# A change to a kernel

A Trainium2 kernel in raw Bass. Each change is traced through the code before it is run; then its result is given, and at the end why.

## The inputs

From the reference program:

~~~python
D_MODEL = 1024
BATCH = 1
SEQ = 1024
DEPTH = 1
GRID_W = 64
N_MIXERS = 3
HEAD_DIM = 64
D_FF = 4 * D_MODEL
D_PLE = 256
NA_HEADS = D_MODEL // HEAD_DIM
NA_KH_MAX = 8
NA_KW = 16
GQA_HEADS = D_MODEL // HEAD_DIM
GQA_KV_HEADS = GQA_HEADS // 4
GQA_GROUP = GQA_HEADS // GQA_KV_HEADS
Q_BLOCK = 128
ROPE_THETA = 10000.0
ML_HEADS = 8
ML_DV = D_MODEL // ML_HEADS
ML_DQK = ML_DV // 2
ML_CHUNK = 64
N_A = (DEPTH + N_MIXERS - 1) // N_MIXERS
N_B = (DEPTH + N_MIXERS - 2) // N_MIXERS
N_C = DEPTH // N_MIXERS
DN_ALPHA = (2 * DEPTH) ** 0.25
DN_BETA = (8 * DEPTH) ** -0.25
EPS = 1e-6
kernel_name = 'hybrid_natten_gqa_mlstm_encoder'
~~~

The reference program's inputs, by name, type and shape:

~~~text
x: float32 [1, 1024, 1024]
p: float32 [1, 1, 1024, 256]
na_w_qkv: float32 [1, 1024, 3072]
na_rpb: float32 [1, 16, 15, 31]
na_w_o: float32 [1, 1024, 1024]
gq_w_qkv: float32 [0, 1024, 1536]
gq_q_norm: float32 [0, 64]
gq_k_norm: float32 [0, 64]
gq_w_o: float32 [0, 1024, 1024]
ml_w_in: float32 [0, 1024, 3104]
ml_b_gates: float32 [0, 32]
ml_norm_g: float32 [0, 1024]
ml_w_o: float32 [0, 1024, 1024]
ln1_g: float32 [1, 1024]
ln1_b: float32 [1, 1024]
w_ff1: float32 [1, 1024, 4096]
w_ff2: float32 [1, 4096, 1024]
ln2_g: float32 [1, 1024]
ln2_b: float32 [1, 1024]
w_ple_gate: float32 [1, 1024, 1024]
w_ple_proj: float32 [1, 256, 1024]
~~~

## The kernel

This version passes the check below. Parts that the changes do not touch are left out, as marked.

~~~python
from contextlib import ExitStack
import numpy as np
import concourse.bass as bass
from concourse import mybir
P = 128
D = 1024
T = 1024
HEAD = 64
HEADS = D // HEAD
PAIRS = HEADS // 2
GRID_W = 64
ROWS = T // GRID_W
KH, KW = 8, 16
GC = 8
GROUPS = T // P
KC = D // P
HALF = 512
DR, DC = 2 * KH - 1, 2 * KW - 1
# ... lines 19 to 24 stand in the diff
F32 = mybir.dt.float32
F32R = mybir.dt.float32r
ALU = mybir.AluOpType
ACT = mybir.ActivationFunctionType
V_, K_, Q_ = range(3)
W_COLUMN = {V_: 2 * D, K_: D, Q_: 0}
PASSES = ((0, 0), (0, 1), (1, 0))
UNITS = 2 * GROUPS
STEPS = UNITS + 4
GROUP_MMS = KC * len(PASSES)
FILL = 6 * GROUP_MMS
# ... lines 36 to 41 stand in the diff
    out = []
    for d in blocks_of(g):
        if out and (g + d) % 4:
            out[-1][1] += 1
# ... lines 46 to 59 left out
def build_program(nc, x, p, w_qkv, rpb, w_o, ln1_g, ln1_b, w_ff1, w_ff2, ln2_g, ln2_b, w_gate, w_proj, mask, out):
    with ExitStack() as ctx:
        S = Shared()
        S.raw = ctx.enter_context(nc.sbuf_tensor("weight_raw", [P, 4, D], F32))
        S.ident = ctx.enter_context(nc.sbuf_tensor("identity", [P, P], F32))
        S.act = [ctx.enter_context(nc.sbuf_tensor(f"act_T_{n}", [P, KC, T], F32R)) for n in ("hi", "lo")]
        S.ps = [ctx.enter_context(nc.psum_tensor(f"bank{i}", [P, HALF], F32)) for i in range(8)]
        S.oT = nc.dram_tensor("attention_T", [PAIRS, P, T], F32).ap()
        S.rpb_rows = nc.dram_tensor("rpb_rows", [GC, HEADS, DR, 3 * GC], F32).ap()
        S.rpb_stored = ctx.enter_context(nc.semaphore("rpb_rows_stored"))
# ... lines 70 to 82 stand in the diff
    return bass.AP(w_qkv.tensor, w_qkv.offset + W_COLUMN[kind] + offset, [[3 * D, P], [P * 3 * D, KC], [1, P]])
def transpose_input(nc, S, x, w_qkv, rpb):
    with ExitStack() as ctx:
        xin = ctx.enter_context(nc.sbuf_tensor("x_tokens", [P, GROUPS, D], F32))
# ... lines 87 to 95 left out
        def _(sp):
            for g in range(GROUPS):
                sp.dma_start(xin[:, g, :], token_tile(x, g)).then_inc(x_in[g], 16)
                if g in (1, 3, 5):
                    kind = g // 2
                    sp.dma_start(S.raw[:, kind, :].rearrange("p (k n) -> p k n", k=KC),
                                 qkv_chunk(w_qkv, kind, 0)).then_inc(S.raw_in[kind], 16)
# ... lines 103 to 106 left out
        def _(pool):
            nc.gpsimd.memset(S.ident[:, :], 0.0).then_inc(zeroed, 1)
# ... lines 109 to 123 left out
        def dest(part, g, q):
            return S.act[part][:, 4 * q:4 * q + 4, g * P:(g + 1) * P]
        def tile(n):
            return S.ps[n % 8][:, :].rearrange("p (i t) -> p i t", i=4)
        @block.scalar
        def _(act):
            for n, (g, q) in enumerate(tiles):
                act.wait_ge(turned, n + 1)
                nc.scalar.activation(dest(0, g, q), tile(n), ACT.Copy).then_inc(hi_done, 1)
            for kind in (V_, K_):
                act.wait_ge(S.raw_in[kind], 16)
                nc.scalar.activation(S.w[0][:, kind, :, :], S.raw[:, kind, :].rearrange("p (k n) -> p k n", k=KC),
                                     ACT.Copy).then_inc(S.w_hi, 1)
        @block.vector
        def _(dve):
            for n, (g, q) in enumerate(tiles):
                dve.wait_ge(hi_done, n + 1)
                nc.vector.tensor_tensor(dest(1, g, q), tile(n), dest(0, g, q).bitcast(F32),
                                        ALU.subtract).then_inc(lo_done, 1)
            for kind in (V_, K_):
                dve.wait_ge(S.w_hi, kind + 1)
                nc.vector.tensor_tensor(S.w[1][:, kind, :, :], S.raw[:, kind, :].rearrange("p (k n) -> p k n", k=KC),
                                        S.w[0][:, kind, :, :].bitcast(F32), ALU.subtract).then_inc(S.w_lo, 1)
# ... lines 147 to 153 stand in the diff
        def sem(name):
            return ctx.enter_context(nc.semaphore(name))
        q_st = sb("q_hi_lo", [P, 2, 2, T], F32R)
        k_st = [sb(f"k_{n}_twice", [P, 2, 2, T], F32R) for n in ("hi", "lo")]
        v_T = sb("v_T", [P, T])
# ... lines 159 to 170 left out
        o_low = sb("out_low_part", [P, 2, HALF])
        o_st = sb("out_T", [P, T])
        proj_full = sem("proj_full")
# ... lines 174 to 188 left out
        turned = sem("tile_turned")
        turned_hi = sem("tile_hi_done")
        turned_lo = sem("tile_lo_done")
        pv_done = sem("pv_done")
# ... lines 193 to 202 stand in the diff
            return bass.AP(base.tensor, base.offset, [list(base.ap[0]), [NB - P, count], [1, P]])
        def pairs_loop(eng, body):
            with eng.Fori(0, PAIRS // 2 - 1) as it:
                for par in range(2):
                    body(2 * it + par, par, True, True)
            body(PAIRS - 2, 0, True, False)
            body(PAIRS - 1, 1, False, False)
        @block.sync
        def _(sp):
            def value(v):
                return in_register(sp, v)
            def load_w(kind, offset):
                sp.dma_start(S.raw[:, kind, :].rearrange("p (k n) -> p k n", k=KC),
                             qkv_chunk(w_qkv, kind, offset)).then_inc(S.raw_in[kind], 16)
            def load_bias(h, offset, built):
                built = value(built)
                for qr in range(ROWS):
                    r0 = min(max(qr - KH // 2, 0), ROWS - KH)
                    start = value(offset + (r0 - qr + KH - 1) * 3 * GC)
# ... lines 222 to 226 left out
            def k_twice(par, jn):
                written = value(6 * jn + (4 + 2))
                for h in range(2):
                    own, other = slice(HEAD * h, HEAD * (h + 1)), slice(HEAD * (1 - h), HEAD * (2 - h))
                    for part in range(2):
                        if h == 0 and part == 0:
                            sp.wait_ge(proj_free, written)
                        sp.dma_start(k_st[part][other, par, h, :].bitcast(F32),
                                     k_st[part][own, par, h, :].bitcast(F32)).then_inc(k_doubled, 16)
            sp.sem_inc(out_stored, 16)
            sp.dma_start(col_mask[:, :], mask).then_inc(mask_loaded, 16)
# ... lines 238 to 242 left out
            for kind in range(3):
                sp.wait_ge(w_hi, kind + 1)
                sp.wait_ge(w_lo, kind + 1)
# ... lines 246 to 249 left out
            def body(j, par, more, loads):
                if loads:
                    column = value(j * P + 2 * P)
                    for kind in range(3):
                        split = value(3 * j + (3 + kind + 1))
                        sp.wait_ge(w_hi, split)
                        sp.wait_ge(w_lo, split)
                        load_w(kind, column)
# ... lines 258 to 272 stand in the diff
            nc.gpsimd.memset(bias_in[:, :, :, :], MASKED).then_inc(bias_reset, 1)
            pool.wait_ge(mask_loaded, 16)
            def split(slot, kind, count):
                pool.wait_ge(w_hi, count)
                nc.gpsimd.tensor_tensor(w[1][:, slot, :, :], S.raw[:, kind, :].rearrange("p (k n) -> p k n", k=KC),
                                        w[0][:, slot, :, :].bitcast(F32), ALU.subtract).then_inc(w_lo, 1)
            def build_bias(h, loads):
                pool.wait_ge(bias_loaded[h], loads)
# ... lines 281 to 288 left out
            split(0, Q_, 3)
            split(1, V_, 4)
            def body(j, par, more, loads):
                if more:
                    split((par + 1 + K_) % 2, K_, 3 * j + (3 + K_ + 1))
                    split((par + 1 + Q_) % 2, Q_, 3 * j + (3 + Q_ + 1))
                    pool.wait_ge(score_done, UNITS * j + (GROUPS + 2))
                    build_bias(0, 16 * ROWS * j + 2 * 16 * ROWS)
                if loads:
                    split(par % 2, V_, 3 * j + (6 + V_ + 1))
# ... lines 299 to 304 stand in the diff
            def split(slot, kind, loads):
                act.wait_ge(S.raw_in[kind], loads)
                nc.scalar.activation(w[0][:, slot, :, :], S.raw[:, kind, :].rearrange("p (k n) -> p k n", k=KC),
                                     ACT.Copy).then_inc(w_hi, 1)
            def evac(par, jn, gi):
# ... lines 310 to 312 left out
                act.wait_ge(proj_full, 6 * jn + (gi + 1))
                dst = q_st if kind == Q_ else k_st[0]
                for h in range(2):
                    rows = slice(HEAD * h, HEAD * (h + 1))
                    nc.scalar.activation(dst[rows, par, h, t * HALF:(t + 1) * HALF], proj_ps[gi % 2][rows, :],
                                         ACT.Copy, scale=Q_SCALE if kind == Q_ else 1.0).then_inc(proj_hi, 1)
            def turned_v(par, jn, t):
                act.wait_ge(v_turned, 2 * jn + (t + 1))
                nc.scalar.activation(v_cat[:, par, 4 * t:4 * t + 4, :, 0, :],
                                     proj_ps[t][:, :].rearrange("p (g h d) -> p g h d", g=4, h=2),
                                     ACT.Copy).then_inc(v_hi, 1)
            def turned_tile(j, u):
# ... lines 325 to 327 left out
                for first, count in runs_of(g):
                    at = first - blocks_of(g)[0]
                    last = nc.scalar.activation(pT_part(pT[0], g, first, count),
                                                tile_ps[u % 2][:, at * P:(at + count) * P].rearrange(
                                                    "p (b q) -> p b q", b=count), ACT.Copy)
# ... lines 333 to 338 left out
                                     bias=nmax[:, u % 4:u % 4 + 1],
                                     accum_out=total[:, u % 4:u % 4 + 1]).then_inc(exp_done, 1)
            def out_low(j, h, b):
# ... lines 342 to 347 stand in the diff
            for t in range(2):
                turned_v(0, 0, t)
            for gi in (2, 3):
                evac(0, 0, gi)
            split(1, V_, 32)
            for gi in (4, 5):
                evac(0, 0, gi)
            def body(j, par, more, loads):
                for s in range(STEPS + 1):
# ... lines 357 to 360 left out
                    if more and s in EVAC_STEP[2:]:
                        evac(1 - par, j + 1, EVAC_STEP.index(s))
                    if more and s - 1 in V_TURN_STEP:
                        turned_v(1 - par, j + 1, V_TURN_STEP.index(s - 1))
# ... lines 365 to 370 stand in the diff
                    if s == EVAC_STEP[1] + 2:
                        act.wait_ge(proj_full, 6 * j + (6 + 2))
                        split((par + 1 + Q_) % 2, Q_, 16 * j + 32)
                    if loads and s == EVAC_STEP[3] + 4:
                        act.wait_ge(proj_full, 6 * j + (6 + 4))
                        split(par % 2, V_, 16 * j + 48)
            pairs_loop(act, body)
        @block.vector
        def _(dve):
            def evac(par, jn, gi):
                kind, t = gi // 2, gi % 2
                cols = slice(t * HALF, (t + 1) * HALF)
                src = proj_ps[gi % 2]
                if kind == V_:
                    dve.wait_ge(proj_full, 6 * jn + (gi + 1))
                    nc.vector.tensor_copy(v_T[:, cols], src[:, :]).then_inc(proj_free, 1)
                    return
                dve.wait_ge(proj_hi, 8 * jn + (2 * (gi - 2) + 2))
                low, high = slice(0, HEAD), slice(HEAD, P)
                if kind == Q_:
                    for own, other, h in ((low, high, 0), (high, low, 1)):
                        last = nc.vector.scalar_tensor_tensor(
                            out=q_st[other, par, h, cols], in0=src[own, :], scalar=Q_SCALE,
# ... lines 394 to 400 left out
            def turned_v(par, jn, t):
                dve.wait_ge(v_hi, 2 * jn + (t + 1))
                dst = v_cat[:, par, 4 * t:4 * t + 4, :, :, :]
                nc.vector.tensor_tensor(dst[:, :, :, 1, :], proj_ps[t][:, :].rearrange("p (g h d) -> p g h d", g=4, h=2),
                                        dst[:, :, :, 0, :].bitcast(F32), ALU.subtract).then_inc(v_lo, 1)
# ... lines 406 to 430 left out
            def normalise(j, u):
# ... lines 432 to 435 left out
                nc.vector.tensor_scalar(prob[:, u % 4, 0:n], prob[:, u % 4, 0:n], recip[:, u % 4:u % 4 + 1], None,
                                        ALU.mult).then_inc(prob_ready, 1)
            def out_sum(j, h, b):
# ... lines 439 to 441 left out
                nc.vector.tensor_tensor(o_st[HEAD * h:HEAD * (h + 1), b * HALF:(b + 1) * HALF],
# ... lines 443 to 451 left out
            def body(j, par, more, loads):
                for s in range(STEPS + 1):
                    if 1 <= s <= UNITS:
                        normalise(j, s - 1)
                    if more and s in EVAC_STEP[0:2]:
                        evac(1 - par, j + 1, EVAC_STEP.index(s))
# ... lines 458 to 461 left out
                    if more and s - 1 in V_TURN_STEP:
                        turned_v(1 - par, j + 1, V_TURN_STEP.index(s - 1))
                    if s < UNITS:
# ... lines 465 to 470 stand in the diff
            def project(par, jn, first, last):
                for m in range(first, last):
                    gi, i = divmod(m, GROUP_MMS)
                    kind, t = gi // 2, gi % 2
                    k, (wp, ap) = i // len(PASSES), PASSES[i % len(PASSES)]
                    if i == 0:
                        if t == 0:
                            pe.wait_ge(w_lo, 3 * jn + (kind + 1))
# ... lines 479 to 481 left out
                    mm = nc.tensor.matmul(proj_ps[gi % 2][:, :], w[wp][:, (par + kind) % 2, k, :],
                                          S.act[ap][:, k, t * HALF:(t + 1) * HALF],
                                          start=(i == 0), stop=(i == GROUP_MMS - 1))
                    if i == GROUP_MMS - 1:
                        mm.then_inc(proj_full, 1)
            def turn_v(jn, t):
                pe.wait_ge(proj_free, 6 * jn + (t + 1 + 2))
                for i in range(4):
                    mm = nc.tensor.transpose(proj_ps[t][:, i * P:(i + 1) * P],
                                             v_T[:, t * HALF + i * P:t * HALF + (i + 1) * P], S.ident[:, :])
                mm.then_inc(v_turned, 1)
            def turn_p(j, u):
                pe.wait_ge(prob_ready, UNITS * j + (u + 1))
                pe.wait_ge(turned_lo, UNITS * j + (u + 1))
                for i in range(len(blocks_of(u % GROUPS))):
                    mm = nc.tensor.transpose(tile_ps[u % 2][:, i * P:(i + 1) * P],
                                             prob[:, u % 4, i * P:(i + 1) * P], S.ident[:, :])
                mm.then_inc(turned, 1)
            def scores(par, j, u):
                h, g = u // GROUPS, u % GROUPS
                keys = blocks_of(g)
                cols = slice((g + keys[0]) * P, (g + keys[-1] + 1) * P)
# ... lines 504 to 507 left out
                for part in range(2):
                    mm = nc.tensor.matmul(score_ps[u % 2][:, 0:P * len(keys)], q_st[:, par, h, g * P:(g + 1) * P],
                                          k_st[part][:, par, h, cols], start=(part == 0), stop=(part == 1))
                mm.then_inc(score_full, 1)
            def weigh_v(par, j, h, k):
# ... lines 513 to 521 left out
                for b in range(2):
# ... lines 523 to 525 left out
                    for part in range(2):
                        at = mine[0] - (k - 1)
                        mm = nc.tensor.matmul(
                            out_ps[b][:, (mine[0] - 4 * b) * P:(mine[-1] + 1 - 4 * b) * P],
                            v_cat[:, par, k, h, :, :].rearrange("p a d -> p (a d)"),
                            pT[part][:, k % 4, at * P:(at + len(mine)) * P],
# ... lines 532 to 537 stand in the diff
                turn_v(0, t)
            project(0, 0, 2 * GROUP_MMS, FILL)
            def body(j, par, more, loads):
# ... lines 541 to 546 stand in the diff
                        turn_p(j, s - 2)
                    for h, k in pv_units_at(s):
# ... lines 549 to 554 stand in the diff
    src = bass.AP(a.tensor, a.offset + row * width + column, [[width, P], [P * width, rows], [1, cols]])
    return sp.dma_start(S.raw[:, slot, :].rearrange("p (k n) -> p k n", k=rows), src)
def broadcast_row(a):
    return bass.AP(a.tensor, a.offset, [[0, P], [1, D]])
LN_STEPS = 6
def layer_norm_start(nc, dve, row, stats, mv, chain, at):
    for h in range(2):
        nc.vector.bn_stats(stats[:, h, :], row[:, h * HALF:(h + 1) * HALF]).then_inc(chain, 1)
# ... lines 563 to 567 left out
def layer_norm_finish(nc, dve, row, mv, gain, shift, chain, at, deviation, count):
    nc.vector.scalar_tensor_tensor(out=row, in0=row, scalar=mv[:, 0:1], in1=gain, op0=ALU.subtract, op1=ALU.mult)\
# ... lines 570 to 573 left out
    return nc.vector.scalar_tensor_tensor(out=row, in0=row, scalar=mv[:, 4:5], in1=shift, op0=ALU.mult, op1=ALU.add)
def output_projection(nc, S, x, w_o, ln_g, ln_b, w_gate):
    with ExitStack() as ctx:
        def sb(name, shape, dt=F32):
            return ctx.enter_context(nc.sbuf_tensor(name, shape, dt))
        def sem(name):
            return ctx.enter_context(nc.semaphore(name))
# ... lines 581 to 613 left out
        def _(sp):
            def value(v):
                return in_register(sp, v)
            def load(t, par):
                place, split, read = value(t * P), value(t + 1), value(2 * t + 2)
                place_x = value(t * (GC * D))
                sp.wait_ge(o_lo, split)
# ... lines 621 to 628 left out
            for n in range(4, KC):
                sp.wait_ge(wo_lo, n - 3)
                load_rows(sp, S, n % 4, w_o, n * P).then_inc(S.wo_in[n % 4], 16)
            sp.dma_start(gain[:, :], broadcast_row(ln_g)).then_inc(ln_in, 16)
            sp.dma_start(shift[:, :], broadcast_row(ln_b)).then_inc(ln_in, 16)
            def store(t, par):
                place, ready = value(t * (P * D)), value(t + 1)
                sp.wait_ge(x1_ready, ready)
                sp.dma_start(bass.AP(S.x1.tensor, place, [[D, P], [1, D]]), x1[:, par, :]).then_inc(x1_stored[par], 16)
# ... lines 638 to 653 left out
        def _(pool):
            pool.sem_inc(o_lo, 2)
            def split(t, par):
                pool.wait_ge(o_hi, t + 1)
                nc.gpsimd.tensor_tensor(o_part[1][:, par, :, :], o_raw[:, par, :, :],
                                        o_part[0][:, par, :, :].bitcast(F32), ALU.subtract).then_inc(o_lo, 1)
# ... lines 660 to 665 left out
        def _(act):
            def split(t, par, nth):
                act.wait_ge(o_in[par], 16 * nth + 16)
                act.wait_ge(y_full, 2 * t + 2)
                nc.scalar.activation(o_part[0][:, par, :, :], o_raw[:, par, :, :], ACT.Copy).then_inc(o_hi, 1)
            def turned_tile(t, par):
                for q in range(2):
                    act.wait_ge(turned, 2 * t + (q + 1))
                    nc.scalar.activation(S.act[0][:, 4 * q:4 * q + 4, bass.ds(t * P, P)], x1_T_tile(par, q),
                                         ACT.Copy).then_inc(turned_hi, 1)
            for n in range(KC):
                if n == 3:
                    split(0, 0, 0)
                act.wait_ge(S.wo_in[n % 4], 16 * (n // 4 + 1))
                nc.scalar.activation(wo[0][:, n, :], S.raw[:, n % 4, :], ACT.Copy).then_inc(wo_hi, 1)
# ... lines 681 to 691 left out
        def _(dve):
            for credit, n in ((y_free, 4), (turned_lo, 4)):
                dve.sem_inc(credit, n)
            for n in range(KC):
                dve.wait_ge(wo_hi, n + 1)
                nc.vector.tensor_tensor(wo[1][:, n, :], S.raw[:, n % 4, :], wo[0][:, n, :].bitcast(F32),
                                        ALU.subtract).then_inc(wo_lo, 1)
            dve.wait_ge(ln_in, 32)
            def body(t, par, nth):
# ... lines 701 to 703 left out
                for h in range(2):
                    cols = slice(h * HALF, (h + 1) * HALF)
# ... lines 706 to 717 left out
            def turned_tile(t, par):
                for q in range(2):
                    dve.wait_ge(turned_hi, 2 * t + (q + 1))
                    nc.vector.tensor_tensor(S.act[1][:, 4 * q:4 * q + 4, bass.ds(t * P, P)], x1_T_tile(par, q),
                                            S.act[0][:, 4 * q:4 * q + 4, bass.ds(t * P, P)].bitcast(F32),
                                            ALU.subtract).then_inc(turned_lo, 1)
            tiles_loop(dve, body)
        @block.tensor
        def _(pe):
            pe.sem_inc(y_full, 4)
            def turn(t, par):
                pe.wait_ge(x1_ready, t + 1)
                for q in range(2):
                    pe.wait_ge(turned_lo, 2 * t + (q + 1))
                    for i in range(4):
                        k = 4 * q + i
                        mm = nc.tensor.transpose(S.ps[4 + 2 * par + q][:, i * P:(i + 1) * P],
                                                 x1[:, par, k * P:(k + 1) * P], S.ident[:, :])
                    mm.then_inc(turned, 1)
            def body(t, par, nth):
# ... lines 738 to 741 left out
                for k in range(KC):
                    if first:
                        pe.wait_ge(wo_lo, k + 1)
                    for h in range(2):
                        for n, (wp, ap) in enumerate(PASSES):
                            mm = nc.tensor.matmul(S.ps[2 * par + h][:, :], o_part[ap][:, par, k, :],
                                                  wo[wp][:, k, h * HALF:(h + 1) * HALF],
                                                  start=(k == 0 and n == 0), stop=(k == KC - 1 and n == 2))
                        if k == KC - 1:
                            mm.then_inc(y_full, 1)
                if not first:
                    turn(t - 1, 1 - par)
                if isinstance(t, int) and t == GROUPS - 1:
                    turn(t, par)
# ... lines 756 to 765 stand in the diff
        def sem(name):
            return ctx.enter_context(nc.semaphore(name))
        y = sb("y", [P, GROUPS, D])
        hid = [sb(f"hidden_T_{n}", [P, BLOCK_CHUNKS, T], F32R) for n in ("hi", "lo")]
        wb = [sb(f"w_ff2_{n}", [P, BLOCK_CHUNKS, D], F32R) for n in ("hi", "lo")]
        w1 = [sb(f"w_ff1_{n}", [P, 2, KC, P], F32R) for n in ("hi", "lo")]
        gated = sb("gated", [P, 2, HALF])
        relu = sb("relu", [P, 2, HALF])
        stats, mv = sb("ln2_stats", [P, 2, 2, 6]), sb("ln2_mean_var", [P, 2, 8])
# ... lines 775 to 785 stand in the diff
        gate_done = sem("gate_done")
        ff1_full = sem("ff1_full")
        relu_done = sem("relu_done")
# ... lines 789 to 793 left out
        ln_in = sem("ln2_in")
        chain = sem("ln2_chain")
        deviation = sem("ln2_deviation")
# ... lines 797 to 805 stand in the diff
            body(BLOCKS - 1, True)
        @block.sync
        def _(sp):
            def value(v):
                return in_register(sp, v)
# ... lines 811 to 851 stand in the diff
            for t in range(GROUPS):
# ... lines 853 to 861 stand in the diff
            kind, c = IN_BLOCK[i]
            return (w1[part][:, c % 2, :, :].rearrange("p k n -> p (k n)") if kind == "ff1" else wb[part][:, c, :])
        @block.gpsimd
        def _(pool):
            def low(dst, hi, slot, count):
                pool.wait_ge(w_hi, count)
                nc.gpsimd.tensor_tensor(dst, S.raw[:, slot, :], hi.bitcast(F32), ALU.subtract).then_inc(w_lo, 1)
            pool.wait_ge(w_lo, W_BLOCK)
            for c in range(2):
                low(block_target(1, 6 + c), block_target(0, 6 + c), c, W_BLOCK + c + 1)
            def body(b, last):
                for i in range(GROUPS1 + 1):
                    for s, after in enumerate(SPLIT_AFTER):
                        if after == i and not (last and s >= 6):
                            low(block_target(1, s), block_target(0, s), IN_BLOCK[s][1] % 4, 8 * b + (W_BLOCK + 2 + s + 1))
            blocks_loop(pool, body)
        @block.scalar
        def _(act):
# ... lines 880 to 908 stand in the diff
                        if after == i and not (last and s >= 6):
# ... lines 910 to 918 stand in the diff
                        nc.scalar.activation(relu[:, i % 2, :], S.ps[i % 4][:, :], ACT.Relu).then_inc(relu_done, 1)
                        act.wait_ge(square, GROUPS1 * b + (i + 1))
                        nc.scalar.activation(hid[0][:, i // 2, (i % 2) * HALF:(i % 2 + 1) * HALF], relu[:, i % 2, :],
                                             ACT.Copy).then_inc(hid_hi, 1)
# ... lines 923 to 925 left out
                nc.scalar.activation(mv[:, t % 2, 3:4], mv[:, t % 2, 2:3], ACT.Sqrt).then_inc(deviation, 1)
        @block.vector
        def _(dve):
# ... lines 929 to 958 stand in the diff
                    dve.wait_ge(relu_done, GROUPS1 * b + (i + 1))
                    nc.vector.tensor_tensor(relu[:, i % 2, :], relu[:, i % 2, :], relu[:, i % 2, :], ALU.mult)\
                        .then_inc(square, 1)
                    dve.wait_ge(hid_hi, GROUPS1 * b + (i + 1))
                    cols = slice((i % 2) * HALF, (i % 2 + 1) * HALF)
                    nc.vector.tensor_tensor(hid[1][:, i // 2, cols], relu[:, i % 2, :],
                                            hid[0][:, i // 2, cols].bitcast(F32), ALU.subtract).then_inc(hid_lo, 1)
                for n in range(TILES2):
                    t, h = divmod(n, 2)
                    cols = slice(h * HALF, (h + 1) * HALF)
                    dve.wait_ge(ff2_full, TILES2 * b + (n + 1))
                    nc.vector.tensor_tensor(y[:, t, cols], y[:, t, cols], S.ps[4 + n % 4][:, :], ALU.add)\
                        .then_inc(y_added, 1)
                    if last and h == 1:
# ... lines 973 to 976 left out
                        layer_norm_finish(nc, dve, y[:, t, :], mv[:, t % 2], S.raw[:, 0, :], S.raw[:, 1, :], chain,
# ... lines 978 to 980 left out
        def _(pe):
            pe.sem_inc(ff1_full, 4)
            def gate_columns(part, k):
                return wb[part][:, k // 2, (k % 2) * HALF:(k % 2 + 1) * HALF]
            def gate(u):
                half, t = divmod(u, GROUPS)
# ... lines 987 to 1026 stand in the diff
                    if th == 0:
                        pe.wait_ge(w_lo, 8 * b + (W_BLOCK + c + 1))
                    pe.wait_ge(hid_lo, GROUPS1 * b + (i + 1))
                    for k in range(KC):
                        for n, (wp, ap) in enumerate(PASSES):
                            mm = nc.tensor.matmul(S.ps[i % 4][:, :], w1[wp][:, c % 2, k, :],
                                                  S.act[ap][:, k, th * HALF:(th + 1) * HALF],
                                                  start=(k == 0 and n == 0), stop=(k == KC - 1 and n == 2))
                    mm.then_inc(ff1_full, 1)
                for n in range(TILES2):
                    t, h = divmod(n, 2)
                    if n == 0:
                        pe.wait_ge(w_lo, 8 * b + (W_BLOCK + 8))
# ... lines 1040 to 1042 left out
                    for k in range(BLOCK_CHUNKS):
                        for i, (wp, ap) in enumerate(PASSES):
                            mm = nc.tensor.matmul(S.ps[4 + n % 4][:, :], hid[ap][:, k, t * P:(t + 1) * P],
                                                  wb[wp][:, k, h * HALF:(h + 1) * HALF],
                                                  start=(k == 0 and i == 0), stop=(k == BLOCK_CHUNKS - 1 and i == 2))
                    mm.then_inc(ff2_full, 1)
# ... lines 1049 to 1069 left out
~~~

## The check

Each version is built for the chip and then run in the instruction-level simulator with its race detector on. The run must end, and the outputs must be finite and agree with the reference within bounds. A version can fail by a data race, a semaphore race, a deadlock, NaN or inf, wrong values, a read of memory that it has not written, or a refusal by the build. The simulator fills memory that was never written with NaN and refuses most reads of bytes that still belong to an earlier tile. The race detector takes semaphore waits and drains, with what follows from them, as order. Queue order serves between TensorE's matmuls and transposes, except in the row-tile case below; on another engine it does not order a compute instruction's write after an earlier compute instruction's read, whatever the distance. It also counts as data races, when nothing orders them, two engines on one PSUM bank and 32-partition quadrant, reads included; two matmuls from different row tiles of one tiling mode into one bank and quadrant; and two Pool instructions in which different Q7 cores both read or both write the same 16 partitions, the cores being counted from each operand's start partition. A wait on an engine's compute instruction covers its earlier compute instructions. Most reads of SBUF or PSUM bytes last written under another tensor's name are refused, padding included.

## Change 1, to the kernel above

~~~diff
--- before.py
+++ after.py
@@ -19,6 +19,7 @@
 NB = 3 * P
 FF = 4 * D
 PLE = 256
+PC = PLE // P
 ALPHA = float(2 ** 0.25)
 EPS = 1e-6
 MASKED = -1e38
@@ -36,6 +37,8 @@
 FILL_STEPS = STEPS - 1
 EVAC_STEP = [(GROUP_MMS * (gi + 1) - 1) * FILL_STEPS // FILL + 1 for gi in range(6)]
 V_TURN_STEP = (4, 7)
+P_TURN_STEP = (1, 3)
+EMBED_FROM = 4
 def blocks_of(g):
     return [d for d in (-1, 0, 1) if 0 <= g + d < GROUPS]
 def runs_of(g):
@@ -70,13 +73,14 @@
         S.raw_in, S.wo_in, S.ff_in = ([ctx.enter_context(nc.semaphore(f"{n}_raw_in{i}")) for i in range(4)]
                                       for n in ("qkv", "w_o", "mlp"))
         S.x1 = nc.dram_tensor("x_after_attention", [GROUPS, P, D], F32).ap()
+        S.embedded = nc.dram_tensor("ple_embedding", [GROUPS, P, D], F32).ap()
         with ExitStack() as first:
             S.w = [first.enter_context(nc.sbuf_tensor(f"w_qkv_{n}", [P, 2, KC, P], F32R)) for n in ("hi", "lo")]
             S.w_hi, S.w_lo = (first.enter_context(nc.semaphore(f"w_{n}_done")) for n in ("hi", "lo"))
             transpose_input(nc, S, x, w_qkv, rpb)
-            attention(nc, S, w_qkv, mask, w_o)
+            attention(nc, S, w_qkv, mask, w_o, p, w_proj)
         output_projection(nc, S, x, w_o, ln1_g, ln1_b, w_gate)
-        mlp(nc, S, p, w_ff1, w_ff2, ln2_g, ln2_b, w_gate, w_proj, out)
+        mlp(nc, S, w_ff1, w_ff2, ln2_g, ln2_b, w_gate, out)
 def in_register(engine, v):
     return v if isinstance(v, int) else engine.snap(v)
 def qkv_chunk(w_qkv, kind, offset):
@@ -147,7 +151,7 @@
 def token_tile(a, g):
     width = a.shape[-1]
     return bass.AP(a.tensor, a.offset + g * GC * width, [[GRID_W * width, ROWS], [width, GC], [1, width]])
-def attention(nc, S, w_qkv, mask, w_o):
+def attention(nc, S, w_qkv, mask, w_o, p, w_proj):
     with ExitStack() as ctx:
         def sb(name, shape, dt=F32):
             return ctx.enter_context(nc.sbuf_tensor(name, shape, dt))
@@ -193,10 +197,25 @@
         low_done = sem("out_low_done")
         out_done = sem("out_done")
         out_stored = sem("out_stored")
+        ple_in = [sem(f"ple_raw_in{i}") for i in range(4)]
+        proj_w_hi = sem("w_proj_hi_done")
+        proj_w_lo = sem("w_proj_lo_done")
+        p_turned = sem("p_turned")
+        p_hi = sem("p_hi_done")
+        p_lo = sem("p_lo_done")
+        embed_full = sem("embed_full")
+        embed_out = sem("embed_out")
+        embed_stored = [sem(f"embed_stored{i}") for i in range(2)]
         block = ctx.enter_context(nc.Block())
         w, w_hi, w_lo = S.w, S.w_hi, S.w_lo
         proj_ps, score_ps, tile_ps, out_ps = S.ps[0:2], S.ps[2:4], S.ps[4:6], S.ps[6:8]
         Q_SCALE = HEAD ** -0.5
+        def embed_place(u):
+            return v_T[:, (u % 2) * HALF:(u % 2 + 1) * HALF]
+        def pT_place(part, n):
+            return S.act[part][:, PC + n % 2, (n // 2) * HALF:(n // 2 + 1) * HALF]
+        def p_turns_at(s):
+            return [2 * P_TURN_STEP.index(s) + i for i in range(2)] if s in P_TURN_STEP else []
         def pT_part(buf, g, first, count):
             slot = (g + first) % 4
             base = buf[:, slot, (1 - first) * P:(2 - first) * P]
@@ -258,15 +277,34 @@
                 for h in range(2):
                     if loads:
                         load_bias(h, j * (2 * DR * 3 * GC) + (4 + h) * DR * 3 * GC, 2 * j + (2 + h + 1 + 2))
+                    if more and not loads and h == 0:
+                        sp.wait_ge(w_lo, 3 * PAIRS)
+                        for n in range(PC):
+                            load_rows(sp, S, n, w_proj, n * P).then_inc(ple_in[n], 16)
+                        for n in range(2):
+                            for i in range(4):
+                                sp.dma_start(S.raw[:, 2 + n, i * PLE:(i + 1) * PLE], token_tile(p, 4 * n + i))\
+                                  .then_inc(ple_in[2 + n], 16)
                     if more and h == 0:
                         k_twice(1 - par, j + 1)
+                if not more:
+                    for n in range(4):
+                        if n < PC:
+                            sp.wait_ge(proj_w_lo, n + 1)
+                        else:
+                            sp.wait_ge(p_turned, 2 * (n - 1))
+                        load_rows(sp, S, n, w_o, n * P).then_inc(S.wo_in[n], 16)
+                    for u in range(2 * GROUPS):
+                        t, half = divmod(u, 2)
+                        sp.wait_ge(embed_out, u + 1)
+                        sp.dma_start(S.embedded[t, :, half * HALF:(half + 1) * HALF], embed_place(u))\
+                          .then_inc(embed_stored[half], 16)
                 place, summed = value(j * (P * T)), value(4 * j + (4 + 2))
                 sp.wait_ge(out_done, summed)
                 sp.dma_start(bass.AP(S.oT.tensor, place, [[T, P], [1, T]]), o_st[:, :]).then_inc(out_stored, 16)
             pairs_loop(sp, body)
-            sp.wait_ge(w_lo, 3 * PAIRS)
-            for n in range(4):
-                load_rows(sp, S, n, w_o, n * P).then_inc(S.wo_in[n], 16)
+            for i in range(2):
+                sp.wait_ge(embed_stored[i], 16 * GROUPS)
             sp.wait_ge(out_stored, 16 * (PAIRS + 1))
         @block.gpsimd
         def _(pool):
@@ -299,6 +337,11 @@
                 if more:
                     pool.wait_ge(score_done, UNITS * j + (UNITS + 2))
                     build_bias(1, 16 * ROWS * j + 2 * 16 * ROWS)
+                if not more:
+                    for n in range(PC):
+                        pool.wait_ge(proj_w_hi, n + 1)
+                        nc.gpsimd.tensor_tensor(S.act[1][:, n, :], S.raw[:, n, :], S.act[0][:, n, :].bitcast(F32),
+                                                ALU.subtract).then_inc(proj_w_lo, 1)
             pairs_loop(pool, body)
         @block.scalar
         def _(act):
@@ -342,6 +385,22 @@
                 act.wait_ge(pv_done, UNITS * j + (GROUPS * h + (5 if b == 0 else 8) + 3))
                 act.wait_ge(out_done, 4 * j + (2 * h + b + 1))
                 nc.scalar.activation(o_low[0:HEAD, b, :], out_ps[b][HEAD:P, :], ACT.Copy).then_inc(low_done, 1)
+            def ple_work(s):
+                if s < PC:
+                    if s == 0:
+                        act.wait_ge(proj_full, 6 * PAIRS)
+                    act.wait_ge(ple_in[s], 16)
+                    nc.scalar.activation(S.act[0][:, s, :], S.raw[:, s, :], ACT.Copy).then_inc(proj_w_hi, 1)
+                if s - 1 in P_TURN_STEP:
+                    for n in p_turns_at(s - 1):
+                        act.wait_ge(p_turned, n + 1)
+                        nc.scalar.activation(pT_place(0, n), proj_ps[n % 2][:, :], ACT.Copy).then_inc(p_hi, 1)
+                if 0 <= s - 1 - EMBED_FROM < 2 * GROUPS:
+                    u = s - 1 - EMBED_FROM
+                    act.wait_ge(embed_full, u + 1)
+                    if u >= 2:
+                        act.wait_ge(embed_stored[u % 2], 16 * (u // 2))
+                    nc.scalar.activation(embed_place(u), proj_ps[u % 2][:, :], ACT.Copy).then_inc(embed_out, 1)
             act.sem_inc(exp_done, 2)
             act.wait_ge(proj_full, 2)
             split(0, Q_, 16)
@@ -365,6 +424,7 @@
                     if s < UNITS:
                         softmax_exp(j, s)
                     if not more:
+                        ple_work(s)
                         continue
                     if s == 1:
                         split((par + 1 + K_) % 2, K_, 16 * j + 32)
@@ -465,6 +525,11 @@
                         add_bias(j, s)
                     if more and s in EVAC_STEP[2:]:
                         evac(1 - par, j + 1, EVAC_STEP.index(s))
+                    if not more:
+                        for n in p_turns_at(s - 1):
+                            dve.wait_ge(p_hi, n + 1)
+                            nc.vector.tensor_tensor(pT_place(1, n), proj_ps[n % 2][:, :], pT_place(0, n).bitcast(F32),
+                                                    ALU.subtract).then_inc(p_lo, 1)
             pairs_loop(dve, body)
         @block.tensor
         def _(pe):
@@ -532,6 +597,28 @@
                             start=(part == 0 and k == (0 if b == 0 else 3)),
                             stop=(part == 1 and k == (4 if b == 0 else 7)), skip_group_check=True)
                 mm.then_inc(pv_done, 1)
+            def turn_p_rows(n):
+                c, th = n % 2, n // 2
+                pe.wait_ge(ple_in[2 + th], 64)
+                if n >= 2:
+                    pe.wait_ge(p_lo, n - 1)
+                for i in range(4):
+                    mm = nc.tensor.transpose(proj_ps[n % 2][:, i * P:(i + 1) * P],
+                                             S.raw[:, 2 + th, i * PLE + c * P:i * PLE + (c + 1) * P], S.ident[:, :])
+                mm.then_inc(p_turned, 1)
+            def embed(u):
+                t, half = divmod(u, 2)
+                if u < 2:
+                    pe.wait_ge(p_lo, 2 * len(P_TURN_STEP))
+                    pe.wait_ge(proj_w_lo, PC)
+                else:
+                    pe.wait_ge(embed_out, u - 1)
+                for k in range(PC):
+                    for n, (wp, ap) in enumerate(PASSES):
+                        mm = nc.tensor.matmul(proj_ps[u % 2][:, :], S.act[ap][:, PC + k, t * P:(t + 1) * P],
+                                              S.act[wp][:, k, half * HALF:(half + 1) * HALF],
+                                              start=(k == 0 and n == 0), stop=(k == PC - 1 and n == 2))
+                mm.then_inc(embed_full, 1)
             pe.sem_inc(pv_done, 3)
             project(0, 0, 0, 2 * GROUP_MMS)
             for t in range(2):
@@ -541,6 +628,8 @@
                 for s in range(STEPS):
                     if more and s < FILL_STEPS:
                         project(1 - par, j + 1, FILL * s // FILL_STEPS, FILL * (s + 1) // FILL_STEPS)
+                    if not more and 0 <= s - EMBED_FROM < 2 * GROUPS:
+                        embed(s - EMBED_FROM)
                     if s < UNITS:
                         scores(par, j, s)
                     if 2 <= s < UNITS + 2:
@@ -549,6 +638,9 @@
                         weigh_v(par, j, h, k)
                     if more and s in V_TURN_STEP:
                         turn_v(j + 1, V_TURN_STEP.index(s))
+                    if not more:
+                        for n in p_turns_at(s):
+                            turn_p_rows(n)
             pairs_loop(pe, body)
 def load_rows(sp, S, slot, a, row, rows=1, cols=D, column=0):
     width = a.shape[-1]
@@ -756,10 +848,9 @@
             tiles_loop(pe, body)
 BLOCK_CHUNKS = 4
 BLOCKS = FF // (BLOCK_CHUNKS * P)
-PC = PLE // P
 def load_gate(sp, S, w_gate, half, i):
     load_rows(sp, S, i, w_gate, 2 * i * P, 2, HALF, half * HALF).then_inc(S.ff_in[i], 16)
-def mlp(nc, S, p, w_ff1, w_ff2, ln_g, ln_b, w_gate, w_proj, out):
+def mlp(nc, S, w_ff1, w_ff2, ln_g, ln_b, w_gate, out):
     with ExitStack() as ctx:
         def sb(name, shape, dt=F32):
             return ctx.enter_context(nc.sbuf_tensor(name, shape, dt))
@@ -775,11 +866,7 @@
         y_in = [sem(f"y_in{t}") for t in range(GROUPS)]
         w_hi = sem("mlp_w_hi_done")
         w_lo = sem("mlp_w_lo_done")
-        p_turned = sem("p_turned")
-        p_hi = sem("p_hi_done")
-        p_lo = sem("p_lo_done")
         gate_full = sem("gate_full")
-        ple_full = sem("ple_full")
         wg_used = sem("w_gate_chunk_used")
         sigmoid = sem("sigmoid_done")
         product = sem("product_done")
@@ -797,9 +884,11 @@
         out_ready = sem("out_ready")
         out_stored = sem("out_stored_final")
         block = ctx.enter_context(nc.Block())
-        W_BLOCK = 2 + 8
+        W_BLOCK = 8
         GROUPS1 = 2 * BLOCK_CHUNKS
         TILES2 = 2 * GROUPS
+        def embedded(t, cols):
+            return hid[t // 4][:, t % 4, cols].bitcast(F32)
         def blocks_loop(eng, body):
             with eng.Fori(0, BLOCKS - 1) as b:
                 body(b, False)
@@ -811,41 +900,31 @@
             def load_ff1(c, column):
                 src = bass.AP(w_ff1.tensor, column, [[FF, P], [P * FF, KC], [1, P]])
                 sp.dma_start(S.raw[:, c, :].rearrange("p (k n) -> p k n", k=KC), src).then_inc(S.ff_in[c], 16)
-            for n in range(PC):
-                sp.wait_ge(w_lo, n + 1)
-                load_rows(sp, S, n, w_proj, n * P).then_inc(S.ff_in[n], 16)
-            for n in range(2):
-                sp.wait_ge(w_lo, 2 + n + 1)
-                for i in range(4):
-                    sp.dma_start(S.raw[:, 2 + n, i * PLE:(i + 1) * PLE], token_tile(p, 4 * n + i))\
-                      .then_inc(S.ff_in[2 + n], 16)
             for t in range(GROUPS):
                 sp.dma_start(y[:, t, :], S.x1[t]).then_inc(y_in[t], 16)
+                sp.dma_start(embedded(t, slice(0, D)), S.embedded[t]).then_inc(y_in[t], 16)
             for i in range(BLOCK_CHUNKS):
-                if i < 2:
-                    sp.wait_ge(w_lo, 4 + i + 1)
-                else:
-                    sp.wait_ge(p_turned, 2 * (i - 1))
+                sp.wait_ge(w_lo, i + 1)
                 load_gate(sp, S, w_gate, 1, i)
             for c in range(BLOCK_CHUNKS):
-                sp.wait_ge(w_lo, 2 + 4 + c + 1)
+                sp.wait_ge(w_lo, 4 + c + 1)
                 load_ff1(c, c * P)
             def body(b, last):
                 row = value(b * (BLOCK_CHUNKS * P * D))
                 for c in range(BLOCK_CHUNKS):
                     place = value(row + c * P * D)
-                    split = value(8 * b + (c + 4 + 7))
+                    split = value(8 * b + (W_BLOCK + c + 1))
                     sp.wait_ge(w_lo, split)
                     sp.dma_start(S.raw[:, c, :], bass.AP(w_ff2.tensor, place, [[D, P], [1, D]]))\
                       .then_inc(S.ff_in[c], 16)
                 if last:
                     for c, a in ((0, ln_g), (1, ln_b)):
-                        sp.wait_ge(w_lo, 8 * BLOCKS + c + 7)
+                        sp.wait_ge(w_lo, 8 * (BLOCKS - 1) + W_BLOCK + 4 + c + 1)
                         sp.dma_start(S.raw[:, c, :], broadcast_row(a)).then_inc(ln_in, 16)
                     return
                 for c in range(BLOCK_CHUNKS):
                     place = value(b * (BLOCK_CHUNKS * P) + (BLOCK_CHUNKS + c) * P)
-                    split = value(8 * b + (8 + c + 7))
+                    split = value(8 * b + (W_BLOCK + 4 + c + 1))
                     sp.wait_ge(w_lo, split)
                     load_ff1(c, place)
             blocks_loop(sp, body)
@@ -853,9 +932,6 @@
                 sp.wait_ge(out_ready, t + 1)
                 sp.dma_start(token_tile(out, t), y[:, t, :]).then_inc(out_stored, 16)
             sp.wait_ge(out_stored, 16 * GROUPS)
-        EARLY = [(i, lambda part, i=i: wb[part][:, i, :]) for i in range(4)]
-        EARLY += [(i, lambda part, i=i: hid[part][:, PC + i, :]) for i in range(PC)]
-        EARLY += EARLY[:4]
         IN_BLOCK = [("ff1", 2), ("ff1", 3), ("ff2", 0), ("ff2", 1), ("ff2", 2), ("ff2", 3), ("ff1", 4), ("ff1", 5)]
         SPLIT_AFTER = [2, 4, 4, 5, 5, 6, 8, 8]
         def block_target(part, i):
@@ -880,29 +956,23 @@
             def high(dst, slot, loads):
                 act.wait_ge(S.ff_in[slot], loads)
                 nc.scalar.activation(dst, S.raw[:, slot, :], ACT.Copy).then_inc(w_hi, 1)
-            P_LOADS = (16, 16, 64, 64)
             for i in range(4):
-                high(EARLY[i][1](0), i, 16)
-            for i in range(PC):
-                high(EARLY[4 + i][1](0), i, 32)
-            for n in range(4):
-                act.wait_ge(p_turned, n + 1)
-                nc.scalar.activation(hid[0][:, n % 2, (n // 2) * HALF:(n // 2 + 1) * HALF], S.ps[4 + n][:, :],
-                                     ACT.Copy).then_inc(p_hi, 1)
+                high(wb[0][:, i, :], i, 16)
             def sigmoids(half):
                 for t in range(GROUPS):
                     u = GROUPS * half + t
                     act.wait_ge(gate_full, u + 1)
                     act.wait_ge(gate_done, u + 1)
-                    nc.scalar.activation(gated[:, u % 2, :], S.ps[u % 2][:, :], ACT.Sigmoid).then_inc(sigmoid, 1)
+                    nc.scalar.activation(gated[:, u % 2, :], S.ps[4 + u % 2][:, :], ACT.Sigmoid).then_inc(sigmoid, 1)
             sigmoids(0)
             for i in range(4):
                 if i < 3:
                     act.wait_ge(wg_used, i + 1)
-                high(EARLY[6 + i][1](0), i, P_LOADS[i] + 32)
+                high(wb[0][:, i, :], i, 32)
             for c in range(2):
-                high(block_target(0, 6 + c), c, P_LOADS[c] + 48)
+                high(block_target(0, 6 + c), c, 48)
             sigmoids(1)
+            act.wait_ge(gate_done, 2 * GROUPS + 2)
             def body(b, last):
                 for i in range(GROUPS1 + 1):
                     for s, after in enumerate(SPLIT_AFTER):
@@ -910,9 +980,8 @@
                             kind, c = IN_BLOCK[s]
                             if kind == "ff1" and s >= 6:
                                 act.wait_ge(ff1_full, GROUPS1 * b + (4 + 2 * (c - 2) + 2))
-                            loads = {0: 4, 1: 5}[0 if kind == "ff1" else 1] + (2 if c >= 4 else 0)
-                            slot = c % 4
-                            high(block_target(0, s), slot, 32 * b + (P_LOADS[slot] + 16 * (loads - 1)))
+                            loads = (3 if kind == "ff1" else 4) + (2 if c >= 4 else 0)
+                            high(block_target(0, s), c % 4, 32 * b + 16 * loads)
                     if i < GROUPS1:
                         act.wait_ge(ff1_full, GROUPS1 * b + (i + 1 + 4))
                         act.wait_ge(hid_lo, GROUPS1 * b + (i + 1 + 2))
@@ -929,30 +998,24 @@
             for credit, n in ((gate_done, 2), (hid_lo, 4), (y_added, 4)):
                 dve.sem_inc(credit, n)
             def low(m):
-                slot, dst = EARLY[m]
                 dve.wait_ge(w_hi, m + 1)
-                nc.vector.tensor_tensor(dst(1), S.raw[:, slot, :], dst(0).bitcast(F32), ALU.subtract).then_inc(w_lo, 1)
-            for m in range(6):
+                nc.vector.tensor_tensor(wb[1][:, m % 4, :], S.raw[:, m % 4, :], wb[0][:, m % 4, :].bitcast(F32),
+                                        ALU.subtract).then_inc(w_lo, 1)
+            for m in range(4):
                 low(m)
-            for n in range(4):
-                dve.wait_ge(p_hi, n + 1)
-                cols = slice((n // 2) * HALF, (n // 2 + 1) * HALF)
-                nc.vector.tensor_tensor(hid[1][:, n % 2, cols], S.ps[4 + n][:, :], hid[0][:, n % 2, cols].bitcast(F32),
-                                        ALU.subtract).then_inc(p_lo, 1)
             for u in range(2 * GROUPS):
                 half, t = divmod(u, GROUPS)
                 cols = slice(half * HALF, (half + 1) * HALF)
                 dve.wait_ge(sigmoid, u + 1)
-                dve.wait_ge(ple_full, u + 1)
-                nc.vector.tensor_tensor(gated[:, u % 2, :], gated[:, u % 2, :], S.ps[2 + u % 2][:, :], ALU.mult)\
+                dve.wait_ge(y_in[t], 32)
+                nc.vector.tensor_tensor(gated[:, u % 2, :], gated[:, u % 2, :], embedded(t, cols), ALU.mult)\
                     .then_inc(product, 1)
-                dve.wait_ge(y_in[t], 16)
                 dve.wait_ge(product, u + 1)
                 nc.vector.scalar_tensor_tensor(out=y[:, t, cols], in0=y[:, t, cols], scalar=ALPHA,
                                                in1=gated[:, u % 2, :], op0=ALU.mult, op1=ALU.add)\
                     .then_inc(gate_done, 1)
                 if u == GROUPS - 1:
-                    for m in range(6, W_BLOCK):
+                    for m in range(4, W_BLOCK):
                         low(m)
             def body(b, last):
                 for i in range(GROUPS1):
@@ -987,40 +1050,16 @@
                 pe.wait_ge(gate_done, u + 1)
                 for k in range(KC):
                     if t == 0 and k % 2 == 0:
-                        pe.wait_ge(w_lo, 6 * half + k // 2 + 1)
+                        pe.wait_ge(w_lo, 4 * half + k // 2 + 1)
                     for n, (wp, ap) in enumerate(PASSES):
-                        mm = nc.tensor.matmul(S.ps[u % 2][:, :], S.act[ap][:, k, t * P:(t + 1) * P],
+                        mm = nc.tensor.matmul(S.ps[4 + u % 2][:, :], S.act[ap][:, k, t * P:(t + 1) * P],
                                               gate_columns(wp, k), start=(k == 0 and n == 0),
                                               stop=(k == KC - 1 and n == 2))
                     if u == GROUPS - 1 and k % 2 and k < KC - 1:
                         mm.then_inc(wg_used, 1)
                 mm.then_inc(gate_full, 1)
-            def turn_p(n):
-                c, th = n % 2, n // 2
-                pe.wait_ge(S.ff_in[2 + th], 16 + 64)
-                for i in range(4):
-                    mm = nc.tensor.transpose(S.ps[4 + n][:, i * P:(i + 1) * P],
-                                             S.raw[:, 2 + th, i * PLE + c * P:i * PLE + (c + 1) * P], S.ident[:, :])
-                mm.then_inc(p_turned, 1)
-            def embed(u):
-                half, t = divmod(u, GROUPS)
-                for k in range(PC):
-                    for n, (wp, ap) in enumerate(PASSES):
-                        mm = nc.tensor.matmul(S.ps[2 + u % 2][:, :], hid[ap][:, k, t * P:(t + 1) * P],
-                                              hid[wp][:, PC + k, half * HALF:(half + 1) * HALF],
-                                              start=(k == 0 and n == 0), stop=(k == PC - 1 and n == 2))
-                mm.then_inc(ple_full, 1)
-            gate(0)
-            gate(1)
-            for n in range(4):
-                turn_p(n)
-            pe.wait_ge(p_lo, 4)
-            embed(0)
-            embed(1)
-            for u in range(2, 2 * GROUPS):
+            for u in range(2 * GROUPS):
                 gate(u)
-                embed(u)
-            pe.wait_ge(gate_done, 2 * GROUPS + 2)
             def body(b, last):
                 for i in range(GROUPS1):
                     c, th = divmod(i, 2)
~~~

### Trace

1. Hunks in order.
 - Constants: `PC` moves up; `P_TURN_STEP = (1, 3)` and `EMBED_FROM = 4` are new.
 - `build_program`: new DRAM tensor `S.embedded`; `p` and `w_proj` go to `attention`.
 - `attention` setup: eleven new semaphores, and helpers over `v_T` and `S.act`.
 - SP: in pair 6 it loads `w_proj` and `p` into `S.raw`; in pair 7 it loads `w_o` and stores `embed_place`.
 - Pool: low part of `w_proj` into `S.act[1]`.
 - ScalarE: `ple_work(s)` after `softmax_exp`.
 - VectorE: low part of transposed `p` after `add_bias`.
 - TensorE: `turn_p_rows` and `embed` on `proj_ps` (banks 0, 1), with `embed` placed before `scores`.
 - `mlp`: the embedding work goes, the embedding arrives by DMA into `hid`, gates move to banks 4 and 5, and `W_BLOCK` drops from 10 to 8.

2. SP, pair 6. `more and not loads` holds only for j = 6. `sp.wait_ge(w_lo, 3 * PAIRS)` is a wait for 24. Could it stall, since `k_twice` follows it? Pool's pair-6 splits are K with count 18+3+1+1 = 23 and Q with count 24. ScalarE's last K load count is 16*6+32 = 128, the eighth load of that slot. `k_twice(1, 7)` serves pair 7's scores, so nothing in pair 6 waits for it. At 24 all three weight slots have been read by both split engines, and slot 3 is not used by the three kinds. The overwrite is ordered.
 Each `p` slot takes four DMAs, and TensorE waits for the full 64, so no partial count is trusted.

3. `S.act` and banks 0 and 1. Could ScalarE overwrite `S.act[0][:, 0, :]` while projections read it? At s = 0 of pair 7, `act.wait_ge(proj_full, 6 * PAIRS)` waits for 48, which is the last projection group. Pool writes `S.act[1]` only after `proj_w_hi`, so it inherits that order.
 `turn_p_rows(0)` and `turn_p_rows(1)` write banks 0 and 1 with only a `ple_in` wait. `scores(par, 7, 0)` stands earlier on the same queue; its printed operands `q_st` and `k_st` come from the evacuations of those banks. Its waits are in lines 504 to 507, left out, so this is not closed on printed text. No fault is claimed from it.

4. Unrolled pair 7 (j = 7, `more` False), TensorE side:
 - s = 0: `scores(7,0)`.
 - s = 1: `scores(7,1)`, then transposes n = 0, 1.
 - s = 2: `scores(7,2)`, `turn_p(7,0)`.
 - s = 3: `scores(7,3)`, `turn_p(7,1)`, then transposes n = 2, 3, which wait for `p_lo` 1 and 2.
 - s = 4: s - `EMBED_FROM` = 0, so `embed(0)` comes first, and only then `scores(7,4)`.

5. First turn, steps 1 and 2. Do the transposes for n = 0, 1 get through? ScalarE at s = 2 runs `softmax_exp(7,2)` and then `ple_work(2)`. There s-1 = 1 is in `P_TURN_STEP`, so `p_hi` goes to 1 and 2. VectorE at s = 2 runs `add_bias(7,2)`, then p_turns_at(1) = [0, 1], so `p_lo` goes to 1 and 2. These need `scores(7,2)`, which TensorE issues at s = 2 with no embedding wait before it. TensorE at s = 3 can therefore issue transposes 2 and 3. This part runs.

6. Second turn, steps 3 and 4. The question is who raises `p_lo` to 4 before `embed(0)`. The wait is `pe.wait_ge(p_lo, 2 * len(P_TURN_STEP))`, that is 4.
 VectorE reaches p_turns_at(s - 1) = [2, 3] only when s - 1 = 3, so at s = 4. In that trip the order is `normalise(7,3)`, the left-out lines, `add_bias(j, s)` with s = 4, and then the new block. So `p_lo` 3 and 4 lie behind `add_bias(7,4)` on VectorE's queue.
 ScalarE supplies `p_hi` 3 and 4 in `ple_work(4)`, since s - 1 = 3. That call stands after `softmax_exp(j, s)` with s = 4.

7. Does `add_bias(7,4)` depend on `scores(7,4)`? The body of `add_bias` is left out. Its unit index is s, the same as in `scores(par, j, s)` and `softmax_exp(j, s)`. Unit 4's scores are first produced by `scores(7,4)`, whose last matmul does `.then_inc(score_full, 1)`. Adding the bias to those scores and taking their exponent cannot precede their computation in a kernel that gives right values. Even if `add_bias` ran early, `softmax_exp(7,4)` needs the scores, and ScalarE holds `p_hi` 3 behind it.

8. The cycle:
 - TensorE stands at `embed(0)`, waiting for `p_lo` >= 4, with `p_lo` at 2.
 - VectorE stands at `add_bias(7,4)`, waiting for unit 4's scores.
 - ScalarE stands at `softmax_exp(7,4)`, waiting for the biased scores, so `p_hi` stays at 2.
 - `scores(7,4)` is the next TensorE work behind the `embed(0)` wait.
 Could TensorE issue `scores(7,4)` past the wait? The Trainium skill's TensorE page says only LDWEIGHTS is pulled ahead and matmuls stay in program order; the wait on its own queue also blocks the later matmuls. No other increment of `p_lo` is printed; its only producer is that VectorE block, with four increments in all. The cycle does not open.

9. Is `proj_w_lo` a second block? Pool in pair 7 reaches its `proj_w_hi` waits after its `split` and `build_bias` work, which `more` and `loads` switch off. ScalarE makes `proj_w_hi` at s = 0 and 1. That count reaches 2 and is not the obstacle.

10. Later parts, briefly. `v_T` halves are written by ScalarE after `embed_full`. TensorE's `turn_v` reads are earlier on its queue, so that wait covers them. The `w_o` loads wait for `proj_w_lo` 1, 2 and `p_turned` 2, 4, which match the slots' readers.
 In `mlp`, slots 0 to 3 load at counts 16 (gate half 0), 32 (gate half 1), 48 (`ff1`), 64 (`ff2`), and `high` uses 16, 32, 48 and 32*b + 48, 64 or 80, which agrees. `y_in` takes two DMAs and VectorE waits for 32. ScalarE writes `hid` only after `gate_done` reaches 2 + 16 = 18, after the last `embedded` read.

11. Weighing. The unseen waits of step 3 would matter only as a possibility. The cycle of steps 6 to 8 follows from printed program order and the data dependence of unit 4's softmax, and it holds on every schedule of pair 7. Four score units finish, then three engines wait on each other before any embedding product is issued. The forecast is a deadlock at step 4 of the last head pair.

Verdict before the run: it deadlocks (chance of passing: 4 in 100).

### Result

The version deadlocked.

~~~text
DeadlockException: Deadlock detected!
simulate(): machine quiescent with 9 timeline(s) still parked — deadlock:
  Core 0: DVE waits for PE, PE waits for DVE.
  The program has branches, so an instruction said to be still to come may never run.
  Core 0: DVE is stuck at I-2359 (EventSemaphore, just before kernel.py:487): score_full (Sem136) is 116 and must be >= 117. PE I-3962 (Matmult, kernel.py:574) would add 1, but comes 8 instructions after I-3953, where PE is stuck; 11 more instructions would add to it.
  Core 0: PE is stuck at I-3953 (EventSemaphore, just before kernel.py:618): p_lo_done (Sem160) is 2 and must be >= 4. DVE I-2363 (TensorTensor, kernel.py:531) would add 1, but comes 4 instructions after I-2359, where DVE is stuck; 1 more instruction would add to it.
  Core 0: SP is stuck at I-703 (DMACopy, kernel.py:300): embed_out (Sem162) is 0 and must be >= 1. ACT I-1423 (Activation, kernel.py:403) would add 1, but comes 6 instructions after I-1412, where ACT is stuck; 15 more instructions would add to it.
  Core 0: ACT is stuck at I-1412 (Activation, kernel.py:381): score_done (Sem137) is 118 and must be >= 119. DVE I-7370 (ISA, kernel.py:488) would add 1, but comes 3 instructions after I-2359, where DVE is stuck; 11 more instructions would add to it.
  Core 0: PL is stuck 
~~~

## Trying a fix

Steps 6 to 8 found this cycle. DVE needs `score_full` 117 with 116 reached: `scores(7,4)`. PE holds it behind `embed(0)`, needing `p_lo` 4 with 2 reached. ACT needs `score_done` 119 with 118 reached. The PL line is cut. `embed` belongs after step 4's attention work.

~~~diff
--- before.py
+++ after.py
@@ -629,6 +629,4 @@
                     if more and s < FILL_STEPS:
                         project(1 - par, j + 1, FILL * s // FILL_STEPS, FILL * (s + 1) // FILL_STEPS)
-                    if not more and 0 <= s - EMBED_FROM < 2 * GROUPS:
-                        embed(s - EMBED_FROM)
                     if s < UNITS:
                         scores(par, j, s)
@@ -642,4 +640,6 @@
                         for n in p_turns_at(s):
                             turn_p_rows(n)
+                        if 0 <= s - EMBED_FROM < 2 * GROUPS:
+                            embed(s - EMBED_FROM)
             pairs_loop(pe, body)
 def load_rows(sp, S, slot, a, row, rows=1, cols=D, column=0):
~~~

At s = 4 `scores(7,4)` is issued first, so VectorE and ScalarE can finish that trip and raise `p_lo` to 4. `EMBED_FROM` stays 4, because 5 would leave `embed(15)` outside the 20 steps. ScalarE now waits in step s for the end of TensorE step s - 1, which likely needs no later ScalarE work. The left-out waits of step 3 and the unrun `mlp` counts are the remaining risk; the printed counts agree. Chance of passing: 83 in 100.

The patched version passed the check.

The pass confirms that the cycle is open and that the printed `mlp` counts and banks hold in the simulator; the patched version was not run on a chip. The forecast's "likely", on what ScalarE's left-out lines need, was a guess that the run bears out. The patch cures the fault and keeps all of the change's work. It gives up only `embed`'s place ahead of a step's attention work. A place directly after `scores(par, j, s)` would likely serve too; it is untried and rests on left-out lines of VectorE and ScalarE.

## Why change 1 failed

A wait placed in an engine's program holds all that follows it there. So its producer may not lie behind anything that needs an instruction standing after the wait. The rule is program order in the code; the Trainium skill adds that matmuls start in program order, that VectorE's queue is strict FIFO and that unsatisfiable waits hang, so a chip would hang too (not run). Before the change nothing stood ahead of `scores` within a step of the last pair, and `embed` ran in `mlp`.

The trace in hindsight. The forecast was right, and steps 6 to 8 decided it. Step 1 is false in "eleven new semaphores": `ple_in` has four, `embed_stored` two and seven are single, so thirteen. Step 7 rested on the left-out body of `add_bias`; the message's wait settles it as read. Step 3 left a doubt about banks 0 and 1 resting on left-out waits; the patched version also transposes into them after `scores` of its step, and the check raised nothing there.

To carry over. When new work is threaded into a software-pipelined loop across engines, take each new wait at its step, find the producer's step and queue position, and check that nothing ahead of that producer needs an instruction behind the wait.
